# A change to a kernel

A Trainium2 kernel in Tile for eight cores. Each change is traced through the code before it is run; then its result is given, and at the end why.

## The inputs

From the reference program:

~~~python
D_MODEL = 1024
BATCH = 1
SEQ = 256
DEPTH = 2
N_MOD = 6
CONV_CH = 512
CONV_WIDTH = 31
N_HEADS = 8
HEAD_DIM = 64
ATTN_W = N_HEADS * HEAD_DIM
IDX_HEADS = 8
IDX_DIM = 32
TOPK_MAX = 256
Q_BLOCK = 128
ROPE_THETA = 10000.0
INDEX_SCALE = (IDX_DIM ** -0.5) * (IDX_HEADS ** -0.5)
N_BRANCH = 2
N_GROUPS = 4
EXPERTS_PER_GROUP = 8
N_EXPERTS = N_GROUPS * EXPERTS_PER_GROUP
TOP_K_INNER = 2
D_EXPERT = 256
EPS = 1e-6
IN_SIZES = (CONV_CH, CONV_CH, ATTN_W, HEAD_DIM, HEAD_DIM, IDX_HEADS * IDX_DIM, IDX_DIM, IDX_HEADS, N_BRANCH * D_MODEL)
N_IN = 2 * CONV_CH + ATTN_W + 2 * HEAD_DIM + IDX_HEADS * IDX_DIM + IDX_DIM + IDX_HEADS + N_BRANCH * D_MODEL
kernel_name = "hybrid_conformer_dsa_hmoe_adaln"
_drawn_inputs = setup_float32
def setup_float32(seed: int = 0) -> dict:
    key = jax.random.key(0)
    ks = jax.random.split(key, 32)
    f32 = jnp.float32
    def nrm(k, shape, scale):
        return jax.random.normal(k, shape, f32) * scale
    D = D_MODEL
    return {
        "x": nrm(ks[0], (BATCH, SEQ, D), 1.0),
        "c": nrm(ks[1], (BATCH, D), 1.0),
        "w_ada": nrm(ks[2], (DEPTH, D, N_MOD * D), 0.5 * D ** -0.5),
        "b_ada": nrm(ks[3], (DEPTH, N_MOD * D), 0.02),
        "g_norm1": 1.0 + nrm(ks[4], (DEPTH, D), 0.02),
        "w_in": nrm(ks[5], (DEPTH, D, N_IN), D ** -0.5),
        "q_norm_g": 1.0 + nrm(ks[6], (DEPTH, HEAD_DIM), 0.02),
        "k_norm_g": 1.0 + nrm(ks[7], (DEPTH, HEAD_DIM), 0.02),
        "conv_w": nrm(ks[8], (DEPTH, CONV_WIDTH, CONV_CH), CONV_WIDTH ** -0.5),
        "conv_b": nrm(ks[9], (DEPTH, CONV_CH), 0.02),
        "conv_ln_g": 1.0 + nrm(ks[10], (DEPTH, CONV_CH), 0.02),
        "conv_ln_b": nrm(ks[11], (DEPTH, CONV_CH), 0.02),
        "w_conv_out": nrm(ks[12], (DEPTH, CONV_CH, D), CONV_CH ** -0.5),
        "b_conv_out": nrm(ks[13], (DEPTH, D), 0.02),
        "w_attn_out": nrm(ks[14], (DEPTH, ATTN_W, D), ATTN_W ** -0.5),
        "w_out": nrm(ks[15], (DEPTH, D, D), D ** -0.5),
        "g_norm2": 1.0 + nrm(ks[16], (DEPTH, D), 0.02),
        "w_group": nrm(ks[17], (DEPTH, D, N_GROUPS), D ** -0.5),
        "b_group": nrm(ks[18], (DEPTH, N_GROUPS), 0.01),
        "w_router": nrm(ks[19], (DEPTH, D, N_EXPERTS), D ** -0.5),
        "b_router": nrm(ks[20], (DEPTH, N_EXPERTS), 0.01),
        "w_gate": nrm(ks[21], (DEPTH, N_EXPERTS, D, D_EXPERT), D ** -0.5),
        "w_up": nrm(ks[22], (DEPTH, N_EXPERTS, D, D_EXPERT), D ** -0.5),
        "w_down": nrm(ks[23], (DEPTH, N_EXPERTS, D_EXPERT, D), D_EXPERT ** -0.5),
    }
def setup_float32(seed=0):
    import zlib
    import numpy as np
    out = dict(_drawn_inputs(seed))
    spreads = {}
    factors = {'g_norm1': 5.105,
     'q_norm_g': 8.0,
     'k_norm_g': 8.0,
     'conv_b': 6.818,
     'conv_ln_g': 5.895,
     'conv_ln_b': 8.0,
     'b_conv_out': 8.0,
     'g_norm2': 3.167,
     'b_group': 8.0,
     'b_router': 6.659}
    for name, (base, spread) in spreads.items():
        noise = np.random.default_rng([zlib.crc32(name.encode()), seed]).standard_normal(out[name].shape)
        drawn = base * np.exp(spread * noise) if base else spread * noise
        out[name] = __import__('jax').numpy.asarray(drawn.astype(out[name].dtype))
    for name, factor in factors.items():
        out[name] = (out[name] * factor).astype(out[name].dtype)
    return out
def setup_inputs():
    return {k: jnp.asarray(v).astype(jnp.bfloat16) for k, v in setup_float32(0).items()}
~~~

## The kernel

This version passes the check below. Parts that the changes do not touch are left out, as marked.

~~~python
import numpy as np
import concourse.bass as bass
from concourse import mybir
F32 = mybir.dt.float32
BF = mybir.dt.bfloat16
F16 = mybir.dt.float16
AF = mybir.ActivationFunctionType
ALU = mybir.AluOpType
AX = mybir.AxisListType
G8 = [list(range(8))]
ALL = ("core_a", "core_b", "hbm")
BIG = 1e30
REPL = -3e38
EPS = 1e-6
def input_shard_spec():
    return {
        "x": (None, ALL, None),
        "w_ada": (None, None, ALL),
        "b_ada": (None, ALL),
        "conv_w": (None, None, ALL),
        "conv_b": (None, ALL),
        "w_conv_out": (None, None, ALL),
# ... lines 23 to 28 left out
def _tables():
    def rope(dim):
        inv = (np.float32(10000.0) ** (-np.arange(0, dim, 2, dtype=np.float32) / np.float32(dim))).astype(np.float32)
        ang = np.arange(256, dtype=np.float32)[:, None] * inv[None, :]
        c, s = np.cos(ang).astype(np.float32).T, np.sin(ang).astype(np.float32).T
        rep = 128 // dim
        return np.tile(np.concatenate([c, c], 0), (rep, 1)), np.tile(np.concatenate([s, s], 0), (rep, 1))
    def perm(dim):
        m = np.zeros((128, 128), np.float32)
        h = dim // 2
        for b in range(0, 128, dim):
            for i in range(h):
                m[b + i + h, b + i] = -1.0
                m[b + i, b + i + h] = 1.0
        return m
# ... lines 44 to 51 left out
    cf = np.concatenate([ident, blk, perm(64), perm(32), selj, mask2, mask4, c64, s64, c32, s32], 1)
# ... lines 53 to 62 left out
    cb = np.concatenate([idb, id2, rep, oh.reshape(128, 512)], 1)
    import ml_dtypes
    return cf.astype(np.float32), own.astype(np.float32), causal, cb.astype(ml_dtypes.bfloat16)
def kernel(tc, ins, outs):
    nc = tc.nc
    V, S, PE, GP, SP = nc.vector, nc.scalar, nc.tensor, nc.gpsimd, nc.sync
    cf_np, own_np, causal_np, cb_np = _tables()
    cf_d = nc.inline_tensor(cf_np, name="ctab_f")
    own_d = nc.inline_tensor(own_np, name="ctab_own")
    cau_d = nc.inline_tensor(causal_np, name="ctab_causal")
    cb_d = nc.inline_tensor(cb_np, name="ctab_b")
    pid = SP.partition_id()
    from contextlib import ExitStack
    with ExitStack() as es:
        cst = es.enter_context(tc.sbuf_pool(name="cst", bufs=1))
        wp = es.enter_context(tc.sbuf_pool(name="wp", bufs=2))
        wp1 = es.enter_context(tc.sbuf_pool(name="wp1", bufs=1))
# ... lines 80 to 83 left out
        class Act:
            keep = {"x", "qb", "kro", "vt", "tg", "mc", "maddb", "cau", "ho", "h2", "iqb", "ikoa", "kroa", "x1"}
            def tile(self, shape, dt, name=None, tag=None, bufs=None):
                n = int(np.prod(shape[1:])) * (4 if dt == F32 else 2)
                if tag is None or tag in self.keep or n < 128:
                    return pool_a.tile(shape, dt, name=name, tag=tag or name, bufs=bufs or 1)
                cls, nb = (("r1k", 14) if n <= 1024 else ("r2k", 5) if n <= 2048 else ("r4k", 1) if tag == "dg" else ("r8k", 4))
                return pool_a.tile(shape, dt, name=name, tag=cls, bufs=nb)
        pool_a = act
        act = Act()
        def pt(shape, dt=F32, name="pst"):
            return ps.tile(shape, dt, name=name, tag="ps")
        rows1 = cst.tile([52, 128], BF, name="rows1")
        SP.dma_start(out=rows1[0:8, :], in_=ins["c"][0, :].rearrange("(r p) -> r p", p=128))
        xrow = cst.tile([32, 1024], BF, name="xrow")
        SP.dma_start(out=xrow[:], in_=ins["x"][0, :, :])
        SP.dma_start(out=rows1[8:24, :], in_=ins["g_norm1"][:, :].rearrange("l (r p) -> (l r) p", p=128))
        SP.dma_start(out=rows1[24:40, :], in_=ins["g_norm2"][:, :].rearrange("l (r p) -> (l r) p", p=128))
        SP.dma_start(out=rows1[40:52, :], in_=ins["b_ada"][:, :].rearrange("l (r p) -> (l r) p", p=128))
        cb = cst.tile([128, cb_np.shape[1]], BF, name="cb")
        SP.dma_start(out=cb[:], in_=cb_d[:, :])
        identb = cb[:, 0:128]
        id2 = cb[:, 128:192]
        rep = cb[0:32, 192:320]
        oh = cb[0:4, 320:832].rearrange("p (e m) -> p e m", e=4)
        w_ada = {}
        def load_ada(l):
            t = wp1.tile([128, 8, 768], BF, name="w_ada", tag="w_ada")
            for hh in range(2):
                SP.dma_start(out=t[:, 4 * hh:4 * hh + 4, :], in_=ins["w_ada"][l, 512 * hh:512 * hh + 512, :].rearrange("(c p) n -> p c n", p=128))
            w_ada[l] = t
        load_ada(0)
        cf = cst.tile([128, cf_np.shape[1]], F32, name="cf")
        SP.dma_start(out=cf[:], in_=cf_d[:, :])
        ident, blk, perm64, perm32 = (cf[:, 128 * i:128 * i + 128] for i in range(4))
        selj, mask2, mask4 = cf[:, 512:544], cf[:, 544:546], cf[:, 546:550]
        c64, s64, c32, s32 = (cf[:, 550 + 256 * i:550 + 256 * i + 256] for i in range(4))
        own = cst.tile([128, 4, 32], F32, name="own")
        SP.dma_start(out=own[:], in_=own_d[bass.ds(pid, 1), :, :, :].rearrange("o p a t -> p (o a) t"))
        cau = cst.tile([32, 256], F32, name="cau")
        SP.dma_start(out=cau[:], in_=cau_d[bass.ds(pid, 1), :, :].rearrange("o q s -> (o q) s"))
        rows2 = cst.tile([98, 128], BF, name="rows2")
        for hh in range(2):
            cs = slice(64 * hh, 64 * hh + 64)
            SP.dma_start(out=rows2[0:16, cs], in_=ins["conv_ln_g"][:, :].rearrange("l (r p) -> (l r) p", p=64))
            SP.dma_start(out=rows2[16:32, cs], in_=ins["conv_ln_b"][:, :].rearrange("l (r p) -> (l r) p", p=64))
            SP.dma_start(out=rows2[32:94, cs], in_=ins["conv_w"][:, :, :].rearrange("l r p -> (l r) p"))
            SP.dma_start(out=rows2[94:96, cs], in_=ins["q_norm_g"][:, :])
            SP.dma_start(out=rows2[96:98, cs], in_=ins["k_norm_g"][:, :])
        brow = cst.tile([1, 2, 64 + 128 + 36], BF, name="brow")
        SP.dma_start(out=brow[:, :, 0:64], in_=ins["conv_b"][:, :].unsqueeze(0))
        SP.dma_start(out=brow[:, :, 64:192], in_=ins["b_conv_out"][:, :].unsqueeze(0))
        SP.dma_start(out=brow[:, :, 192:196], in_=ins["b_group"][:, :].unsqueeze(0))
        SP.dma_start(out=brow[:, :, 196:228], in_=ins["b_router"][:, :].unsqueeze(0))
        onesb = cst.tile([1, 256], BF, name="onesb")
        V.memset(onesb[:], 1.0)
        onesD = cst.tile([128, 128], F32, name="onesD")
        V.memset(onesD[:], 1.0 / 1024)
        onesC = cst.tile([64, 64], F32, name="onesC")
        V.memset(onesC[:], 1.0 / 512)
        epst = cst.tile([128, 1], F32, name="epst")
        V.memset(epst[:], EPS)
        W = {}
        def load_w(l):
            d = {}
            wi = ins["w_in"]
            def kc(ap):
                return ap.rearrange("(c p) n -> p c n", p=128)
            qkvi = wp1.tile([128, 8, 936], BF, name="w_qkvi", tag="w_qkvi")
            for hh in range(2):
                SP.dma_start(out=qkvi[:, 4 * hh:4 * hh + 4, :], in_=kc(wi[l, 512 * hh:512 * hh + 512, 1024:1960]))
            ab = wp.tile([128, 8, 2, 64], BF, name="w_ab", tag="w_ab")
            SP.dma_start(out=ab[:, :, 0, :], in_=kc(wi[l, :, bass.ds(pid * 64, 64)]))
            SP.dma_start(out=ab[:, :, 1, :], in_=kc(wi[l, :, bass.ds(pid * 64 + 512, 64)]))
            gt = wp.tile([128, 8, 2, 128], BF, name="w_gt", tag="w_gt")
            SP.dma_start(out=gt[:, :, 0, :], in_=kc(wi[l, :, bass.ds(pid * 128 + 1960, 128)]))
            SP.dma_start(out=gt[:, :, 1, :], in_=kc(wi[l, :, bass.ds(pid * 128 + 2984, 128)]))
            co = wp.tile([64, 8, 128], BF, name="w_co", tag="w_co")
            SP.dma_start(out=co[:], in_=ins["w_conv_out"][l, :, :].rearrange("(b p) n -> p b n", p=64))
            ao = wp.tile([64, 8, 128], BF, name="w_ao", tag="w_ao")
            SP.dma_start(out=ao[:], in_=ins["w_attn_out"][l, :, :].rearrange("(b p) n -> p b n", p=64))
            rt = wp.tile([128, 8, 36], BF, name="w_rt", tag="w_rt")
            SP.dma_start(out=rt[:, :, 0:4], in_=kc(ins["w_group"][l, :, :]))
            SP.dma_start(out=rt[:, :, 4:36], in_=kc(ins["w_router"][l, :, :]))
            wo = wp1.tile([128, 8, 1024], BF, name="w_o", tag="w_o")
            for hh in range(2):
                SP.dma_start(out=wo[:, 4 * hh:4 * hh + 4, :], in_=kc(ins["w_out"][l, 512 * hh:512 * hh + 512, :]))
            kk = wp1.tile([128, 8, 2, 64], BF, name="w_kk", tag="w_kk")
            GP.tensor_copy(out=kk[:], in_=qkvi[:, :, 512:576].unsqueeze(2).broadcast_to([128, 8, 2, 64]))
            ik = wp1.tile([128, 8, 4, 32], BF, name="w_ik", tag="w_ik")
            GP.tensor_copy(out=ik[:], in_=qkvi[:, :, 896:928].unsqueeze(2).broadcast_to([128, 8, 4, 32]))
            W[l] = dict(qkvi=qkvi, ab=ab, gt=gt, co=co, ao=ao, rt=rt, wo=wo, kk=kk, ik=ik)
        def load_e(l, e):
            g = moe.tile([128, 8, 256], BF, name="w_g", tag="w_g")
            SP.dma_start(out=g[:], in_=ins["w_gate"][l, e, :, :].rearrange("(c p) n -> p c n", p=128))
            u = moe.tile([128, 8, 256], BF, name="w_u", tag="w_u")
            SP.dma_start(out=u[:], in_=ins["w_up"][l, e, :, :].rearrange("(c p) n -> p c n", p=128))
            d = moe.tile([128, 2, 1024], BF, name="w_d", tag="w_d")
            SP.dma_start(out=d[:], in_=ins["w_down"][l, e, :, :].rearrange("(c p) n -> p c n", p=128))
            return g, u, d
        def xchg(out, in_, kind, pat):
            with tc.collective(replica_groups=G8, shared_outs=[out[:]], sems=1) as cc:
                (recv,) = cc.sems
                n = cc.remote_dma_broadcast_einops(out[:], in_[:], remote_sem=recv, **{kind: pat})
                cc.wait_inc(recv, n, acquire=[out[:]])
        def rsq(dst, src):
            y0 = act.tile(list(dst.shape), F32, name="rsy", tag="rsy")
            S.activation(y0[:], src[:], AF.Sqrt, bias=epst[:dst.shape[0]])
            V.reciprocal(out=dst[:], in_=y0[:])
        def split(hi, lo, src):
            V.tensor_copy(out=hi, in_=src)
            V.tensor_tensor(out=lo, in0=src, in1=hi, op=ALU.subtract)
        p1 = pt([128, 52])
        PE.matmul(p1[:], lhsT=rows1[:], rhs=identb[0:52, 0:52], start=True, stop=True)
        col1 = cst.tile([128, 52], F32, name="col1")
        V.tensor_copy(out=col1[:], in_=p1[:])
# ... lines 200 to 203 left out
        th = act.tile([128, 8], F32, name="c_th")
        S.activation(th[:], ccol, AF.Tanh, scale=0.5)
        sc = act.tile([128, 8], F32, name="c_s")
        V.scalar_tensor_tensor(out=sc[:], in0=th[:], scalar=1.0, in1=ccol, op0=ALU.add, op1=ALU.mult)
        sc2 = act.tile([128, 8], F32, name="c_s2")
        V.tensor_scalar(out=sc2[:], in0=sc[:], scalar1=0.5, scalar2=None, op0=ALU.mult)
        chl = cst.tile([128, 8, 2], F16, name="chl")
        split(chl[:, :, 0], chl[:, :, 1], sc2[:])
        moda = {}
        def ada(l):
            pm = pt([128, 6, 2])
            for m in range(6):
                for k in range(8):
                    PE.matmul(pm[:, m, :], lhsT=w_ada[l][:, k, 128 * m:128 * m + 128], rhs=chl[:, k, :], start=k == 0, stop=k == 7)
            mo = cst.tile([128, 6], F32, name=f"modo{l}")
            V.tensor_reduce(out=mo[:], in_=pm[:], axis=AX.X, op=ALU.add)
            mo2 = cst.tile([128, 6], F32, name=f"modp{l}")
            V.tensor_tensor(out=mo2[:], in0=mo[:], in1=bacol[l], op=ALU.add)
            ma = cst.tile([128, 8, 6], F32, name=f"moda{l}")
            xchg(ma, mo2, "repeat", "R p f -> S p R f")
            moda[l] = ma[:].rearrange("p r i -> p (r i)")
        ada(0)
        load_w(0)
        load_ada(1)
# ... lines 228 to 230 left out
        x = act.tile([128, 8, 32], F32, name="x", tag="x", bufs=2)
        V.tensor_copy(out=x[:], in_=px[:])
        p2 = pt([128, 98])
        PE.matmul(p2[:], lhsT=rows2[:], rhs=identb[0:98, 0:98], start=True, stop=True)
        col2 = cst.tile([128, 98], F32, name="col2")
        V.tensor_copy(out=col2[:], in_=p2[:])
        col2b = cst.tile([128, 62], BF, name="col2b")
        V.tensor_scalar(out=col2b[:], in0=p2[:, 32:94], scalar1=0.5, scalar2=None, op0=ALU.mult)
        lnh = cst.tile([64, 32], F32, name="lnh")
        V.tensor_scalar(out=lnh[:], in0=col2[0:64, 0:32], scalar1=0.5, scalar2=None, op0=ALU.mult)
        exq = {(0, e): load_e(0, e) for e in range(4)}
        def norm_h(x, gcol, l, jshift, jscale, nm):
            sq = act.tile([128, 8, 32], F32, name="sq", tag="sq")
            V.tensor_tensor(out=sq[:], in0=x[:], in1=x[:], op=ALU.mult)
            rd = act.tile([128, 32], F32, name="rd", tag="rd")
            V.tensor_reduce(out=rd[:], in_=sq[:].rearrange("p c t -> p t c"), axis=AX.X, op=ALU.add)
            pr = pt([128, 32])
            PE.matmul(pr[:], lhsT=onesD[:], rhs=rd[:], start=True, stop=True)
            rs = act.tile([128, 32], F32, name="rs", tag="rs")
            rsq(rs, pr)
            A = act.tile([128, 8], F32, name="A", tag="A")
            V.scalar_tensor_tensor(out=A[:], in0=moda[l][:, 8 * jscale:8 * jscale + 8], scalar=1.0, in1=gcol, op0=ALU.add, op1=ALU.mult)
            t1 = act.tile([128, 8, 32], F32, name="t1", tag="t1")
            V.tensor_tensor(out=t1[:], in0=x[:], in1=rs[:].unsqueeze(1).broadcast_to([128, 8, 32]), op=ALU.mult)
            t2 = act.tile([128, 8, 32], F32, name="t2", tag="t2")
            V.tensor_tensor(out=t2[:], in0=t1[:], in1=A[:].unsqueeze(2).broadcast_to([128, 8, 32]), op=ALU.mult)
            t3 = act.tile([128, 8, 32], F32, name="t3", tag="t3")
            V.tensor_tensor(out=t3[:], in0=t2[:], in1=moda[l][:, 8 * jshift:8 * jshift + 8].unsqueeze(2).broadcast_to([128, 8, 32]), op=ALU.add)
            ho = act.tile([128, 2, 8, 32], F16, name=nm, tag=nm)
            split(ho[:, 0, :, :], ho[:, 1, :, :].bitcast(BF), t3[:])
            return ho
        for l in range(2):
            w = W[l]
            ho = norm_h(x, g1col[l], l, 0, 1, "ho")
            ha = act.tile([128, 8, 2, 8, 32], F16, name="ha", tag="ha")
            xchg(ha, ho, "repeat", "R p h c t -> S p R h c t")
            def hloc(k, v):
                a = ho[:, v, k, :]
                return a if v == 0 else a.bitcast(BF)
            def hall(k, v):
                a = ha[:, :, v, k, :]
                return a if v == 0 else a.bitcast(BF)
            KV = [(k, v) for k in range(8) for v in range(2)]
# ... lines 274 to 277 left out
            q0 = act.tile([128, 4, 32], F32, name="q0", tag="q0")
            V.tensor_scalar(out=q0[:], in0=pq[:], scalar1=col2[:, 94 + l:95 + l], scalar2=None, op0=ALU.mult)
            qs = act.tile([128, 4, 32], F32, name="qs", tag="qs")
# ... lines 281 to 285 left out
            iq0 = act.tile([128, 2, 32], F32, name="iq0", tag="iq0")
            V.tensor_copy(out=iq0[:], in_=piq[:])
            hr4 = act.tile([128, 2, 8, 4, 32], F16, name="hr4", tag="hr4")
# ... lines 289 to 294 left out
            iw8 = act.tile([128, 2, 4], F32, name="iw8", tag="iw8")
            V.tensor_tensor(out=iw8[:], in0=piw[:].rearrange("p (t j) -> p t j", j=4), in1=mask4.unsqueeze(1).broadcast_to([128, 2, 4]), op=ALU.mult)
            iw = act.tile([128, 2], F32, name="iw", tag="iw")
            V.tensor_reduce(out=iw[:], in_=iw8[:], axis=AX.X, op=ALU.add)
            def rope(src, n, perm, cosb, sinb, nm):
                pr = pt([128, n])
                PE.matmul(pr[:], lhsT=perm, rhs=src, start=True, stop=True)
                a = act.tile([128, n], F32, name=nm + "a", tag=nm + "a")
                b = act.tile([128, n], F32, name=nm + "b", tag=nm + "b")
                V.tensor_tensor(out=a[:], in0=src, in1=cosb, op=ALU.mult)
                sh = [128, n // 32, 32] if len(cosb.shape) == 3 else [128, n]
                prv = pr[:].rearrange("p (a t) -> p a t", t=32) if len(sh) == 3 else pr[:]
                bv = b[:].rearrange("p (a t) -> p a t", t=32) if len(sh) == 3 else b[:]
                V.tensor_tensor(out=bv, in0=prv, in1=sinb, op=ALU.mult)
                V.tensor_tensor(out=a[:], in0=a[:], in1=b[:], op=ALU.add)
                return a
            def rope_own(src, m, perm, ci, nm):
                pr = pt([128, m, 32])
                PE.matmul(pr[:], lhsT=perm, rhs=src, start=True, stop=True)
                a = act.tile([128, m, 32], F32, name=nm + "a", tag=nm + "a")
                b = act.tile([128, m, 32], F32, name=nm + "b", tag=nm + "b")
                V.tensor_tensor(out=a[:], in0=src, in1=own[:, ci, :].unsqueeze(1).broadcast_to([128, m, 32]), op=ALU.mult)
                V.tensor_tensor(out=b[:], in0=pr[:], in1=own[:, ci + 1, :].unsqueeze(1).broadcast_to([128, m, 32]), op=ALU.mult)
                V.tensor_tensor(out=a[:], in0=a[:], in1=b[:], op=ALU.add)
                return a
            pqn = pt([128, 4, 32])
            PE.matmul(pqn[:], lhsT=blk, rhs=qs[:], start=True, stop=True)
            qr = act.tile([128, 4, 32], F32, name="qr", tag="qr")
# ... lines 323 to 325 left out
            qb = act.tile([128, 4, 2, 32], F32, name="qb", tag="qb")
# ... lines 327 to 329 left out
            iqb = act.tile([128, 2, 4, 32], F32, name="iqb", tag="iqb")
# ... lines 331 to 335 left out
            ik0 = act.tile([128, 256], F32, name="ik0", tag="ik0")
# ... lines 337 to 340 left out
            k0 = act.tile([128, 256], F32, name="k0", tag="k0")
            V.tensor_scalar(out=k0[:], in0=pk[:], scalar1=col2[:, 96 + l:97 + l], scalar2=None, op0=ALU.mult)
            ks = act.tile([128, 256], F32, name="ks", tag="ks")
            S.activation(ks[:], pk[:], AF.Square)
            iko = rope(ik0[:], 256, perm32, c32, s32, "iko")
            rel = act.tile([128, 2, 256], F32, name="rel", tag="rel")
# ... lines 347 to 353 left out
            wk = act.tile([32, 256], F32, name="wk", tag="wk")
            V.tensor_tensor(out=wk[:], in0=psc[:], in1=cau[:], op=ALU.add)
            for it in range(8):
                m8 = act.tile([32, 8], F32, name="m8", tag="m8", bufs=2)
                V.max(out=m8[:], in_=wk[:])
                V.match_replace(out=wk[:], in_to_replace=m8[:], in_values=wk[:], imm_value=REPL)
            madd = act.tile([32, 256], F32, name="madd", tag="madd")
            V.tensor_scalar(out=madd[:], in0=wk[:], scalar1=REPL, scalar2=-BIG, op0=ALU.not_equal, op1=ALU.mult)
            maddb = act.tile([32, 256], BF, name="maddb", tag="maddb")
# ... lines 363 to 365 left out
            kr = act.tile([128, 256], F32, name="kr", tag="kr")
# ... lines 367 to 372 left out
            vT = act.tile([64, 256], F32, name="vT", tag="vT")
# ... lines 374 to 377 left out
            vt = act.tile([128, 2, 64], F32, name="vt", tag="vt")
# ... lines 379 to 382 left out
            tb = act.tile([64, 256], F32, name="tb", tag="tb")
            S.activation(tb[:], pab[64:128, :], AF.Tanh, scale=0.5)
            glu = act.tile([64, 256], F32, name="glu", tag="glu")
            V.scalar_tensor_tensor(out=glu[:], in0=tb[:], scalar=1.0, in1=pab[0:64, :], op0=ALU.add, op1=ALU.mult)
            gh = act.tile([128, 286], F16, name="gh", tag="gh")
# ... lines 388 to 390 left out
            dg = act.tile([128, 31, 64], BF, name="dg", tag="dg")
# ... lines 392 to 397 left out
            cy = act.tile([64, 256], F32, name="cy", tag="cy")
            S.copy(cy[:], pc[:])
            ca = act.tile([64, 8, 32], F32, name="ca", tag="ca")
            xchg(ca, cy, "rearrange", "R p (S t) -> S p R t")
            cr = act.tile([64, 32], F32, name="cr", tag="cr")
# ... lines 403 to 405 left out
            xc = act.tile([64, 8, 32], F32, name="xc", tag="xc")
            V.tensor_tensor(out=xc[:], in0=ca[:], in1=pmu[:].unsqueeze(1).broadcast_to([64, 8, 32]), op=ALU.subtract)
            xq = act.tile([64, 8, 32], F32, name="xq", tag="xq")
            V.tensor_tensor(out=xq[:], in0=xc[:], in1=xc[:], op=ALU.mult)
            cr2 = act.tile([64, 32], F32, name="cr2", tag="cr2")
# ... lines 411 to 413 left out
            crs = act.tile([64, 32], F32, name="crs", tag="crs")
# ... lines 415 to 419 left out
            cz = act.tile([64, 8, 32], F32, name="cz", tag="cz")
            V.scalar_tensor_tensor(out=cz[:], in0=xq[:], scalar=1.0, in1=xc[:], op0=ALU.add, op1=ALU.mult)
            czh = act.tile([64, 2, 8, 32], F16, name="czh", tag="czh")
            split(czh[:, 0], czh[:, 1].bitcast(BF), cz[:])
            cza = act.tile([64, 8, 2, 8, 32], F16, name="cza", tag="cza")
            xchg(cza, czh, "repeat", "R p h b t -> S p R h b t")
# ... lines 426 to 429 left out
            tg = act.tile([128, 2, 256], F32, name="tg", tag="tg")
# ... lines 431 to 437 left out
            mc = act.tile([128, 256], F32, name="mc", tag="mc")
            V.scalar_tensor_tensor(out=mc[:], in0=tg[:, 0, :], scalar=1.0, in1=pyc[:], op0=ALU.add, op1=ALU.mult)
            P = act.tile([128, 2, 256], F32, name="P", tag="P")
            sm = act.tile([128, 2], F32, name="sm", tag="sm")
            dgi = act.tile([128, 2, 128], F32, name="dgi", tag="dgi")
            for t in range(2):
# ... lines 444 to 446 left out
                mx = act.tile([128, 1], F32, name="mx", tag="mx", bufs=2)
                V.tensor_reduce(out=mx[:], in_=pS[:], axis=AX.X, op=ALU.max)
                nmx = act.tile([128, 1], F32, name="nmx", tag="nmx", bufs=2)
                V.tensor_scalar(out=nmx[:], in0=mx[:], scalar1=-0.125, scalar2=None, op0=ALU.mult)
                S.activation(P[:, t, :], pS[:], AF.Exp, bias=nmx[:], scale=0.125, accum_out=sm[:, t:t + 1])
                ri = act.tile([128, 1], F32, name="ri", tag="ri", bufs=2)
                V.reciprocal(out=ri[:], in_=sm[:, t:t + 1])
                V.tensor_scalar(out=dgi[:, t, :], in0=ident, scalar1=ri[:], scalar2=None, op0=ALU.mult)
            pT = act.tile([128, 2, 256], F32, name="pT", tag="pT")
# ... lines 456 to 466 left out
            oh_ = act.tile([64, 2, 8, 32], F16, name="oh_", tag="oh_")
            split(oh_[:, 0].rearrange("p h q -> p (h q)"), oh_[:, 1].bitcast(BF).rearrange("p h q -> p (h q)"), po[:])
            oa = act.tile([64, 8, 2, 8, 32], F16, name="oa", tag="oa")
# ... lines 470 to 475 left out
            ma = act.tile([128, 256], F32, name="ma", tag="ma")
            V.scalar_tensor_tensor(out=ma[:], in0=tg[:, 1, :], scalar=1.0, in1=pya[:], op0=ALU.add, op1=ALU.mult)
            V.tensor_tensor(out=ma[:], in0=ma[:], in1=mc[:], op=ALU.add)
            mh = act.tile([128, 8, 2, 32], F16, name="mh", tag="mh")
            mav = ma[:].rearrange("p (s t) -> p s t", t=32)
            split(mh[:, :, 0, :], mh[:, :, 1, :].bitcast(BF), mav)
            mo = act.tile([128, 8, 2, 32], F16, name="mo", tag="mo")
# ... lines 483 to 488 left out
            hg = act.tile([128, 8], F32, name="hg", tag="hg")
            V.tensor_scalar(out=hg[:], in0=moda[l][:, 16:24], scalar1=0.5, scalar2=None, op0=ALU.mult)
            dx = act.tile([128, 8, 32], F32, name="dx", tag="dx")
            V.tensor_tensor(out=dx[:], in0=pw[:], in1=hg[:].unsqueeze(2).broadcast_to([128, 8, 32]), op=ALU.mult)
            x1 = act.tile([128, 8, 32], F32, name="x1", tag="x", bufs=2)
            V.tensor_tensor(out=x1[:], in0=x[:], in1=dx[:], op=ALU.add)
            if l == 0:
                ada(1)
                load_w(1)
            h2 = norm_h(x1, g2col[l], l, 3, 4, "h2")
            NV = 2 if l == 0 else 1
            h2a = act.tile([128, 8, NV, 8, 32], F16, name="h2a", tag="ha")
            h2s = h2[:] if NV == 2 else h2[:, 0:1]
            with tc.collective(replica_groups=G8, shared_outs=[h2a[:]], sems=1) as cc:
                (recv,) = cc.sems
                n = cc.remote_dma_broadcast_einops(h2a[:], h2s, remote_sem=recv, repeat="R p h c t -> S p R h c t")
                cc.wait_inc(recv, n, acquire=[h2a[:]])
# ... lines 506 to 510 left out
            lg = act.tile([32, 36], F32, name="lg", tag="lg")
            V.tensor_copy(out=lg[:], in_=pr[:])
            gm = act.tile([32, 1], F32, name="gm", tag="gm")
            V.tensor_reduce(out=gm[:], in_=lg[:, 0:4], axis=AX.X, op=ALU.max)
            ngm = act.tile([32, 1], F32, name="ngm", tag="ngm")
            V.tensor_scalar(out=ngm[:], in0=gm[:], scalar1=-1.0, scalar2=None, op0=ALU.mult)
            ge = act.tile([32, 4], F32, name="ge", tag="ge")
            gs = act.tile([32, 1], F32, name="gs", tag="gs")
            S.activation(ge[:], lg[:, 0:4], AF.Exp, bias=ngm[:], accum_out=gs[:])
            goh = act.tile([32, 4], F32, name="goh", tag="goh")
            V.tensor_scalar(out=goh[:], in0=lg[:, 0:4], scalar1=gm[:], scalar2=None, op0=ALU.is_equal)
            em = act.tile([32, 4, 8], F32, name="em", tag="em")
            V.tensor_tensor(out=em[:], in0=lg[:, 4:36].rearrange("p (g e) -> p g e", e=8), in1=goh[:].unsqueeze(2).broadcast_to([32, 4, 8]), op=ALU.mult)
            ei = act.tile([32, 8], F32, name="ei", tag="ei")
            V.tensor_reduce(out=ei[:], in_=em[:].rearrange("p g e -> p e g"), axis=AX.X, op=ALU.add)
            t8 = act.tile([32, 8], F32, name="t8", tag="t8")
            V.max(out=t8[:], in_=ei[:])
            nt = act.tile([32, 1], F32, name="nt", tag="nt")
            V.tensor_scalar(out=nt[:], in0=t8[:, 0:1], scalar1=-1.0, scalar2=None, op0=ALU.mult)
            ee = act.tile([32, 8], F32, name="ee", tag="ee")
            S.activation(ee[:], ei[:], AF.Exp, bias=nt[:])
            e2 = act.tile([32, 8], F32, name="e2", tag="e2")
            es_ = act.tile([32, 1], F32, name="es_", tag="es_")
            V.scalar_tensor_tensor(out=e2[:], in0=ei[:], scalar=t8[:, 1:2], in1=ee[:], op0=ALU.is_ge, op1=ALU.mult, accum_out=es_[:])
            den = act.tile([32, 1], F32, name="den", tag="den")
            V.tensor_tensor(out=den[:], in0=es_[:], in1=gs[:], op=ALU.mult)
            rden = act.tile([32, 1], F32, name="rden", tag="rden")
            V.reciprocal(out=rden[:], in_=den[:])
            V.tensor_scalar(out=e2[:], in0=e2[:], scalar1=rden[:], scalar2=None, op0=ALU.mult)
            cm = act.tile([32, 4, 8], F32, name="cm", tag="cm")
# ... lines 541 to 543 left out
            cmT = act.tile([32, 2, 32], F16, name="cmT", tag="cmT")
            split(cmT[:, 0, :], cmT[:, 1, :], pct[:])
            cma = act.tile([4, 8, 2, 32], F16, name="cma", tag="cma")
            xchg(cma, cmT, "rearrange", "R (S e) v t -> S e R v t")
            yp = [psy.tile([128, 2, 256], F32, name=f"yp{i}", tag=f"yp{i}") for i in range(4)]
            for e in range(4):
# ... lines 550 to 552 left out
                for pdst, wt in ((pgt, wg), (put, wu)):
                    for m in range(2):
                        KN = [(k, v) for k in range(8) for v in range(NV)]
# ... lines 556 to 558 left out
                tgt = act.tile([128, 2, 256], F32, name="tgt", tag="tgt", bufs=2)
                S.activation(tgt[:], pgt[:], AF.Tanh, scale=0.5)
                sg = act.tile([128, 2, 256], F32, name="sg", tag="sg", bufs=2)
# ... lines 562 to 565 left out
                cbs = act.tile([128, 256], F32, name="cbs", tag="cbs", bufs=2)
                S.activation(cbs[:], pcb[:], AF.Copy, scale=0.5)
                V.tensor_tensor(out=sg[:], in0=sg[:], in1=put[:], op=ALU.mult)
                hd = act.tile([128, 2, 256], F32, name="hd", tag="hd", bufs=2)
                GP.tensor_tensor(out=hd[:], in0=sg[:], in1=cbs[:].unsqueeze(1).broadcast_to([128, 2, 256]), op=ALU.mult)
                hh = act.tile([128, 2, 256], F16, name="hh", tag="hh", bufs=2)
                V.tensor_copy(out=hh[:], in_=hd[:])
                if NV == 2:
                    hlw = act.tile([128, 2, 256], BF, name="hlw", tag="hlw", bufs=2)
# ... lines 575 to 581 left out
                if l == 0:
                    exq[(1, e)] = load_e(1, e)
            PDT = F32 if l == 0 else BF
            yo = act.tile([128, 8, 8, 32], PDT, name="yo", tag="yo")
# ... lines 586 to 592 left out
            yi = act.tile([128, 8, 8, 32], PDT, name="yi", tag="yi")
            xchg(yi, yo, "rearrange", "R p S c t -> S p R c t")
            ys = act.tile([128, 256], F32, name="ys", tag="ys")
# ... lines 596 to 598 left out
            x = act.tile([128, 8, 32], F32, name="x2", tag="x", bufs=2)
            V.tensor_tensor(out=x[:].rearrange("p c t -> p (c t)"), in0=x1[:].rearrange("p c t -> p (c t)"), in1=ys[:], op=ALU.add)
        xo = act.tile([32, 1024], BF, name="xo")
# ... lines 602 to 606 left out
        xa = wp1.tile([32, 8, 1024], BF, name="xa", tag="w_o")
        xchg(xa, xo, "repeat", "R p f -> S p R f")
        SP.dma_start(out=outs[0][0, :, :].rearrange("(r p) f -> p r f", p=32), in_=xa[:])
~~~

## The check

Each version is built for the chip and then run in the instruction-level simulator with its race detector on. The run must end, and the outputs must be finite and agree with the reference within bounds. A version can fail by a data race, a semaphore race, a deadlock, NaN or inf, wrong values, a read of memory that it has not written, or a refusal by the build. The simulator fills memory that was never written with NaN and refuses most reads of bytes that still belong to an earlier tile. Tile gives a tile its slot at its first write; tiles of one tag take their slots in the order in which the code first writes them, while other ready work may be reordered; a deadlock over slots is found when the kernel is built.

## Change 1, to the kernel above

~~~diff
--- before.py
+++ after.py
@@ -93,15 +93,18 @@
         act = Act()
         def pt(shape, dt=F32, name="pst"):
             return ps.tile(shape, dt, name=name, tag="ps")
+        after = [None]
+        def ld(out, in_):
+            d = SP.dma_start(out=out, in_=in_)
+            if after[0] is not None:
+                tc.add_manual_dep(d.ins, after[0].ins.name, mybir.DependencyInfo(mybir.DependencyClass.Sync, mybir.DependencyReason.DATA), reason="load window")
+            return d
         rows1 = cst.tile([52, 128], BF, name="rows1")
         SP.dma_start(out=rows1[0:8, :], in_=ins["c"][0, :].rearrange("(r p) -> r p", p=128))
         xrow = cst.tile([32, 1024], BF, name="xrow")
         SP.dma_start(out=xrow[:], in_=ins["x"][0, :, :])
-        SP.dma_start(out=rows1[8:24, :], in_=ins["g_norm1"][:, :].rearrange("l (r p) -> (l r) p", p=128))
-        SP.dma_start(out=rows1[24:40, :], in_=ins["g_norm2"][:, :].rearrange("l (r p) -> (l r) p", p=128))
-        SP.dma_start(out=rows1[40:52, :], in_=ins["b_ada"][:, :].rearrange("l (r p) -> (l r) p", p=128))
         cb = cst.tile([128, cb_np.shape[1]], BF, name="cb")
-        SP.dma_start(out=cb[:], in_=cb_d[:, :])
+        SP.dma_start(out=cb[:, 0:128], in_=cb_d[:, 0:128])
         identb = cb[:, 0:128]
         id2 = cb[:, 128:192]
         rep = cb[0:32, 192:320]
@@ -109,32 +112,20 @@
         w_ada = {}
         def load_ada(l):
             t = wp1.tile([128, 8, 768], BF, name="w_ada", tag="w_ada")
-            for hh in range(2):
-                SP.dma_start(out=t[:, 4 * hh:4 * hh + 4, :], in_=ins["w_ada"][l, 512 * hh:512 * hh + 512, :].rearrange("(c p) n -> p c n", p=128))
+            for hh in range(4):
+                ld(t[:, 2 * hh:2 * hh + 2, :], ins["w_ada"][l, 256 * hh:256 * hh + 256, :].rearrange("(c p) n -> p c n", p=128))
             w_ada[l] = t
         load_ada(0)
+        SP.dma_start(out=rows1[8:24, :], in_=ins["g_norm1"][:, :].rearrange("l (r p) -> (l r) p", p=128))
+        SP.dma_start(out=rows1[24:40, :], in_=ins["g_norm2"][:, :].rearrange("l (r p) -> (l r) p", p=128))
+        SP.dma_start(out=rows1[40:52, :], in_=ins["b_ada"][:, :].rearrange("l (r p) -> (l r) p", p=128))
         cf = cst.tile([128, cf_np.shape[1]], F32, name="cf")
-        SP.dma_start(out=cf[:], in_=cf_d[:, :])
+        SP.dma_start(out=cf[:, 0:550], in_=cf_d[:, 0:550])
         ident, blk, perm64, perm32 = (cf[:, 128 * i:128 * i + 128] for i in range(4))
         selj, mask2, mask4 = cf[:, 512:544], cf[:, 544:546], cf[:, 546:550]
         c64, s64, c32, s32 = (cf[:, 550 + 256 * i:550 + 256 * i + 256] for i in range(4))
         own = cst.tile([128, 4, 32], F32, name="own")
         SP.dma_start(out=own[:], in_=own_d[bass.ds(pid, 1), :, :, :].rearrange("o p a t -> p (o a) t"))
-        cau = cst.tile([32, 256], F32, name="cau")
-        SP.dma_start(out=cau[:], in_=cau_d[bass.ds(pid, 1), :, :].rearrange("o q s -> (o q) s"))
-        rows2 = cst.tile([98, 128], BF, name="rows2")
-        for hh in range(2):
-            cs = slice(64 * hh, 64 * hh + 64)
-            SP.dma_start(out=rows2[0:16, cs], in_=ins["conv_ln_g"][:, :].rearrange("l (r p) -> (l r) p", p=64))
-            SP.dma_start(out=rows2[16:32, cs], in_=ins["conv_ln_b"][:, :].rearrange("l (r p) -> (l r) p", p=64))
-            SP.dma_start(out=rows2[32:94, cs], in_=ins["conv_w"][:, :, :].rearrange("l r p -> (l r) p"))
-            SP.dma_start(out=rows2[94:96, cs], in_=ins["q_norm_g"][:, :])
-            SP.dma_start(out=rows2[96:98, cs], in_=ins["k_norm_g"][:, :])
-        brow = cst.tile([1, 2, 64 + 128 + 36], BF, name="brow")
-        SP.dma_start(out=brow[:, :, 0:64], in_=ins["conv_b"][:, :].unsqueeze(0))
-        SP.dma_start(out=brow[:, :, 64:192], in_=ins["b_conv_out"][:, :].unsqueeze(0))
-        SP.dma_start(out=brow[:, :, 192:196], in_=ins["b_group"][:, :].unsqueeze(0))
-        SP.dma_start(out=brow[:, :, 196:228], in_=ins["b_router"][:, :].unsqueeze(0))
         onesb = cst.tile([1, 256], BF, name="onesb")
         V.memset(onesb[:], 1.0)
         onesD = cst.tile([128, 128], F32, name="onesD")
@@ -144,48 +135,51 @@
         epst = cst.tile([128, 1], F32, name="epst")
         V.memset(epst[:], EPS)
         W = {}
-        def load_w(l):
-            d = {}
-            wi = ins["w_in"]
-            def kc(ap):
-                return ap.rearrange("(c p) n -> p c n", p=128)
+        wi = ins["w_in"]
+        def kc(ap):
+            return ap.rearrange("(c p) n -> p c n", p=128)
+        def load_w1(l):
             qkvi = wp1.tile([128, 8, 936], BF, name="w_qkvi", tag="w_qkvi")
-            for hh in range(2):
-                SP.dma_start(out=qkvi[:, 4 * hh:4 * hh + 4, :], in_=kc(wi[l, 512 * hh:512 * hh + 512, 1024:1960]))
-            ab = wp.tile([128, 8, 2, 64], BF, name="w_ab", tag="w_ab")
-            SP.dma_start(out=ab[:, :, 0, :], in_=kc(wi[l, :, bass.ds(pid * 64, 64)]))
-            SP.dma_start(out=ab[:, :, 1, :], in_=kc(wi[l, :, bass.ds(pid * 64 + 512, 64)]))
-            gt = wp.tile([128, 8, 2, 128], BF, name="w_gt", tag="w_gt")
-            SP.dma_start(out=gt[:, :, 0, :], in_=kc(wi[l, :, bass.ds(pid * 128 + 1960, 128)]))
-            SP.dma_start(out=gt[:, :, 1, :], in_=kc(wi[l, :, bass.ds(pid * 128 + 2984, 128)]))
-            co = wp.tile([64, 8, 128], BF, name="w_co", tag="w_co")
-            SP.dma_start(out=co[:], in_=ins["w_conv_out"][l, :, :].rearrange("(b p) n -> p b n", p=64))
-            ao = wp.tile([64, 8, 128], BF, name="w_ao", tag="w_ao")
-            SP.dma_start(out=ao[:], in_=ins["w_attn_out"][l, :, :].rearrange("(b p) n -> p b n", p=64))
-            rt = wp.tile([128, 8, 36], BF, name="w_rt", tag="w_rt")
-            SP.dma_start(out=rt[:, :, 0:4], in_=kc(ins["w_group"][l, :, :]))
-            SP.dma_start(out=rt[:, :, 4:36], in_=kc(ins["w_router"][l, :, :]))
-            wo = wp1.tile([128, 8, 1024], BF, name="w_o", tag="w_o")
-            for hh in range(2):
-                SP.dma_start(out=wo[:, 4 * hh:4 * hh + 4, :], in_=kc(ins["w_out"][l, 512 * hh:512 * hh + 512, :]))
+            for hh in range(4):
+                ld(qkvi[:, 2 * hh:2 * hh + 2, :], kc(wi[l, 256 * hh:256 * hh + 256, 1024:1960]))
             kk = wp1.tile([128, 8, 2, 64], BF, name="w_kk", tag="w_kk")
             GP.tensor_copy(out=kk[:], in_=qkvi[:, :, 512:576].unsqueeze(2).broadcast_to([128, 8, 2, 64]))
             ik = wp1.tile([128, 8, 4, 32], BF, name="w_ik", tag="w_ik")
             GP.tensor_copy(out=ik[:], in_=qkvi[:, :, 896:928].unsqueeze(2).broadcast_to([128, 8, 4, 32]))
-            W[l] = dict(qkvi=qkvi, ab=ab, gt=gt, co=co, ao=ao, rt=rt, wo=wo, kk=kk, ik=ik)
+            W[l] = dict(qkvi=qkvi, kk=kk, ik=ik)
+        def load_w2(l):
+            ab = wp.tile([128, 8, 2, 64], BF, name="w_ab", tag="w_ab")
+            ld(ab[:, :, 0, :], kc(wi[l, :, bass.ds(pid * 64, 64)]))
+            ld(ab[:, :, 1, :], kc(wi[l, :, bass.ds(pid * 64 + 512, 64)]))
+            gt = wp.tile([128, 8, 2, 128], BF, name="w_gt", tag="w_gt")
+            ld(gt[:, :, 0, :], kc(wi[l, :, bass.ds(pid * 128 + 1960, 128)]))
+            ld(gt[:, :, 1, :], kc(wi[l, :, bass.ds(pid * 128 + 2984, 128)]))
+            co = wp.tile([64, 8, 128], BF, name="w_co", tag="w_co")
+            ld(co[:], ins["w_conv_out"][l, :, :].rearrange("(b p) n -> p b n", p=64))
+            ao = wp.tile([64, 8, 128], BF, name="w_ao", tag="w_ao")
+            ld(ao[:], ins["w_attn_out"][l, :, :].rearrange("(b p) n -> p b n", p=64))
+            rt = wp.tile([128, 8, 36], BF, name="w_rt", tag="w_rt")
+            ld(rt[:, :, 0:4], kc(ins["w_group"][l, :, :]))
+            ld(rt[:, :, 4:36], kc(ins["w_router"][l, :, :]))
+            W[l].update(ab=ab, gt=gt, co=co, ao=ao, rt=rt)
+        def load_w3(l):
+            wo = wp1.tile([128, 8, 1024], BF, name="w_o", tag="w_o")
+            for hh in range(4):
+                ld(wo[:, 2 * hh:2 * hh + 2, :], kc(ins["w_out"][l, 256 * hh:256 * hh + 256, :]))
+            W[l].update(wo=wo)
         def load_e(l, e):
             g = moe.tile([128, 8, 256], BF, name="w_g", tag="w_g")
-            SP.dma_start(out=g[:], in_=ins["w_gate"][l, e, :, :].rearrange("(c p) n -> p c n", p=128))
+            ld(g[:], ins["w_gate"][l, e, :, :].rearrange("(c p) n -> p c n", p=128))
             u = moe.tile([128, 8, 256], BF, name="w_u", tag="w_u")
-            SP.dma_start(out=u[:], in_=ins["w_up"][l, e, :, :].rearrange("(c p) n -> p c n", p=128))
+            ld(u[:], ins["w_up"][l, e, :, :].rearrange("(c p) n -> p c n", p=128))
             d = moe.tile([128, 2, 1024], BF, name="w_d", tag="w_d")
-            SP.dma_start(out=d[:], in_=ins["w_down"][l, e, :, :].rearrange("(c p) n -> p c n", p=128))
+            ld(d[:], ins["w_down"][l, e, :, :].rearrange("(c p) n -> p c n", p=128))
             return g, u, d
         def xchg(out, in_, kind, pat):
             with tc.collective(replica_groups=G8, shared_outs=[out[:]], sems=1) as cc:
                 (recv,) = cc.sems
                 n = cc.remote_dma_broadcast_einops(out[:], in_[:], remote_sem=recv, **{kind: pat})
-                cc.wait_inc(recv, n, acquire=[out[:]])
+                return cc.wait_inc(recv, n, acquire=[out[:]])
         def rsq(dst, src):
             y0 = act.tile(list(dst.shape), F32, name="rsy", tag="rsy")
             S.activation(y0[:], src[:], AF.Sqrt, bias=epst[:dst.shape[0]])
@@ -211,34 +205,26 @@
         split(chl[:, :, 0], chl[:, :, 1], sc2[:])
         moda = {}
         def ada(l):
-            pm = pt([128, 6, 2])
-            for m in range(6):
-                for k in range(8):
-                    PE.matmul(pm[:, m, :], lhsT=w_ada[l][:, k, 128 * m:128 * m + 128], rhs=chl[:, k, :], start=k == 0, stop=k == 7)
+            pm = pt([128, 6, 4, 2])
+            for hf in range(4):
+                for m in range(6):
+                    for k in range(2):
+                        PE.matmul(pm[:, m, hf, :], lhsT=w_ada[l][:, 2 * hf + k, 128 * m:128 * m + 128], rhs=chl[:, 2 * hf + k, :], start=k == 0, stop=k == 1)
             mo = cst.tile([128, 6], F32, name=f"modo{l}")
-            V.tensor_reduce(out=mo[:], in_=pm[:], axis=AX.X, op=ALU.add)
+            V.tensor_reduce(out=mo[:], in_=pm[:].rearrange("p m a b -> p m (a b)"), axis=AX.X, op=ALU.add)
             mo2 = cst.tile([128, 6], F32, name=f"modp{l}")
             V.tensor_tensor(out=mo2[:], in0=mo[:], in1=bacol[l], op=ALU.add)
             ma = cst.tile([128, 8, 6], F32, name=f"moda{l}")
             xchg(ma, mo2, "repeat", "R p f -> S p R f")
             moda[l] = ma[:].rearrange("p r i -> p (r i)")
+        load_w1(0)
         ada(0)
-        load_w(0)
-        load_ada(1)
         px = pt([128, 8, 32])
         for c in range(8):
             PE.matmul(px[:, c, :], lhsT=xrow[:, 128 * c:128 * c + 128], rhs=identb[0:32, 0:32], start=True, stop=True)
         x = act.tile([128, 8, 32], F32, name="x", tag="x", bufs=2)
         V.tensor_copy(out=x[:], in_=px[:])
-        p2 = pt([128, 98])
-        PE.matmul(p2[:], lhsT=rows2[:], rhs=identb[0:98, 0:98], start=True, stop=True)
-        col2 = cst.tile([128, 98], F32, name="col2")
-        V.tensor_copy(out=col2[:], in_=p2[:])
-        col2b = cst.tile([128, 62], BF, name="col2b")
-        V.tensor_scalar(out=col2b[:], in0=p2[:, 32:94], scalar1=0.5, scalar2=None, op0=ALU.mult)
-        lnh = cst.tile([64, 32], F32, name="lnh")
-        V.tensor_scalar(out=lnh[:], in0=col2[0:64, 0:32], scalar1=0.5, scalar2=None, op0=ALU.mult)
-        exq = {(0, e): load_e(0, e) for e in range(4)}
+        exq = {}
         def norm_h(x, gcol, l, jshift, jscale, nm):
             sq = act.tile([128, 8, 32], F32, name="sq", tag="sq")
             V.tensor_tensor(out=sq[:], in0=x[:], in1=x[:], op=ALU.mult)
@@ -262,15 +248,47 @@
         for l in range(2):
             w = W[l]
             ho = norm_h(x, g1col[l], l, 0, 1, "ho")
-            ha = act.tile([128, 8, 2, 8, 32], F16, name="ha", tag="ha")
-            xchg(ha, ho, "repeat", "R p h c t -> S p R h c t")
+            hah = act.tile([128, 8, 8, 32], F16, name="hah", tag="hah")
+            hal = act.tile([128, 8, 8, 32], F16, name="hal", tag="hal")
+            with tc.collective(replica_groups=G8, shared_outs=[hah[:], hal[:]], sems=2) as cc:
+                n = cc.remote_dma_broadcast_einops(hah[:], ho[:, 0], remote_sem=cc.sems[0], repeat="R p c t -> S p R c t")
+                n = cc.remote_dma_broadcast_einops(hal[:], ho[:, 1], remote_sem=cc.sems[1], repeat="R p c t -> S p R c t")
+                cc.wait_inc(cc.sems[0], n, acquire=[hah[:]])
+                wha = cc.wait_inc(cc.sems[1], n, acquire=[hal[:]])
+            if l == 0:
+                after[0] = wha
+                ld(cf[:, 550:], cf_d[:, 550:])
+                ld(cb[:, 128:], cb_d[:, 128:])
+                cau = cst.tile([32, 256], F32, name="cau")
+                ld(cau[:], cau_d[bass.ds(pid, 1), :, :].rearrange("o q s -> (o q) s"))
+                rows2 = cst.tile([98, 128], BF, name="rows2")
+                for hh in range(2):
+                    cs = slice(64 * hh, 64 * hh + 64)
+                    ld(rows2[0:16, cs], ins["conv_ln_g"][:, :].rearrange("l (r p) -> (l r) p", p=64))
+                    ld(rows2[16:32, cs], ins["conv_ln_b"][:, :].rearrange("l (r p) -> (l r) p", p=64))
+                    ld(rows2[32:94, cs], ins["conv_w"][:, :, :].rearrange("l r p -> (l r) p"))
+                    ld(rows2[94:96, cs], ins["q_norm_g"][:, :])
+                    ld(rows2[96:98, cs], ins["k_norm_g"][:, :])
+                brow = cst.tile([1, 2, 64 + 128 + 36], BF, name="brow")
+                ld(brow[:, :, 0:64], ins["conv_b"][:, :].unsqueeze(0))
+                ld(brow[:, :, 64:192], ins["b_conv_out"][:, :].unsqueeze(0))
+                ld(brow[:, :, 192:196], ins["b_group"][:, :].unsqueeze(0))
+                ld(brow[:, :, 196:228], ins["b_router"][:, :].unsqueeze(0))
+                load_w2(0)
+                p2 = pt([128, 98])
+                PE.matmul(p2[:], lhsT=rows2[:], rhs=identb[0:98, 0:98], start=True, stop=True)
+                col2 = cst.tile([128, 98], F32, name="col2")
+                V.tensor_copy(out=col2[:], in_=p2[:])
+                col2b = cst.tile([128, 62], BF, name="col2b")
+                V.tensor_scalar(out=col2b[:], in0=p2[:, 32:94], scalar1=0.5, scalar2=None, op0=ALU.mult)
+                lnh = cst.tile([64, 32], F32, name="lnh")
+                V.tensor_scalar(out=lnh[:], in0=col2[0:64, 0:32], scalar1=0.5, scalar2=None, op0=ALU.mult)
             def hloc(k, v):
                 a = ho[:, v, k, :]
                 return a if v == 0 else a.bitcast(BF)
             def hall(k, v):
-                a = ha[:, :, v, k, :]
-                return a if v == 0 else a.bitcast(BF)
-            KV = [(k, v) for k in range(8) for v in range(2)]
+                return hah[:, :, k, :] if v == 0 else hal[:, :, k, :].bitcast(BF)
+            KV = [(k, v) for v in range(2) for k in range(8)]
             pq = pt([128, 4, 32])
             for m in range(4):
                 for k, v in KV:
@@ -398,7 +416,10 @@
             cy = act.tile([64, 256], F32, name="cy", tag="cy")
             S.copy(cy[:], pc[:])
             ca = act.tile([64, 8, 32], F32, name="ca", tag="ca")
-            xchg(ca, cy, "rearrange", "R p (S t) -> S p R t")
+            wca = xchg(ca, cy, "rearrange", "R p (S t) -> S p R t")
+            if l == 0:
+                after[0] = wca
+                load_w3(0)
             cr = act.tile([64, 32], F32, name="cr", tag="cr")
             V.tensor_reduce(out=cr[:], in_=ca[:].rearrange("p r t -> p t r"), axis=AX.X, op=ALU.add)
             pmu = pt([64, 32])
@@ -422,7 +443,12 @@
             czh = act.tile([64, 2, 8, 32], F16, name="czh", tag="czh")
             split(czh[:, 0], czh[:, 1].bitcast(BF), cz[:])
             cza = act.tile([64, 8, 2, 8, 32], F16, name="cza", tag="cza")
-            xchg(cza, czh, "repeat", "R p h b t -> S p R h b t")
+            wcz = xchg(cza, czh, "repeat", "R p h b t -> S p R h b t")
+            after[0] = wcz
+            if l == 0:
+                exq[(0, 0)] = load_e(0, 0)
+            else:
+                exq[(1, 3)] = load_e(1, 3)
             pg = pt([128, 2, 256])
             for g in range(2):
                 for k, v in KV:
@@ -492,9 +518,6 @@
             V.tensor_tensor(out=dx[:], in0=pw[:], in1=hg[:].unsqueeze(2).broadcast_to([128, 8, 32]), op=ALU.mult)
             x1 = act.tile([128, 8, 32], F32, name="x1", tag="x", bufs=2)
             V.tensor_tensor(out=x1[:], in0=x[:], in1=dx[:], op=ALU.add)
-            if l == 0:
-                ada(1)
-                load_w(1)
             h2 = norm_h(x1, g2col[l], l, 3, 4, "h2")
             NV = 2 if l == 0 else 1
             h2a = act.tile([128, 8, NV, 8, 32], F16, name="h2a", tag="ha")
@@ -502,7 +525,15 @@
             with tc.collective(replica_groups=G8, shared_outs=[h2a[:]], sems=1) as cc:
                 (recv,) = cc.sems
                 n = cc.remote_dma_broadcast_einops(h2a[:], h2s, remote_sem=recv, repeat="R p h c t -> S p R h c t")
-                cc.wait_inc(recv, n, acquire=[h2a[:]])
+                wh2 = cc.wait_inc(recv, n, acquire=[h2a[:]])
+            if l == 0:
+                after[0] = wh2
+                for e in range(1, 4):
+                    exq[(0, e)] = load_e(0, e)
+                load_ada(1)
+                load_w1(1)
+                load_w2(1)
+                load_w3(1)
             pr = pt([32, 36])
             for k, v in KV:
                 lh = h2[:, v, k, :]
@@ -579,8 +610,10 @@
                         for v in range(NV):
                             PE.matmul(dst, lhsT=wd[:, k, 128 * c:128 * c + 128], rhs=(hh if v == 0 else hlw)[:, k, :],
                                       start=(e == 0 and c % 2 == 0 and k == 0 and v == 0), stop=(e == 3 and k == 1 and v == NV - 1), skip_group_check=True)
-                if l == 0:
+                if l == 0 and e < 3:
                     exq[(1, e)] = load_e(1, e)
+                if l == 0 and e == 1:
+                    ada(1)
             PDT = F32 if l == 0 else BF
             yo = act.tile([128, 8, 8, 32], PDT, name="yo", tag="yo")
             for i in range(4):
~~~

### Trace

1. Hunks in order.
 - `ld(out, in_)` is added: a SP load plus a manual Sync edge to `after[0]`.
 - `cb` and `cf` load in two column parts; the `rows1` loads move after `load_ada(0)`; `w_ada` loads in four parts.
 - The `cau`, `rows2`, `brow` loads move into the layer loop.
 - `load_w` becomes `load_w1` (qkvi, kk, ik), `load_w2` (ab, gt, co, ao, rt), `load_w3` (wo).
 - `xchg` returns `cc.wait_inc(...)`.
 - `ada` uses `pm` of [128, 6, 4, 2].
 - `ha` becomes `hah` and `hal`, one collective with two semaphores; KV becomes v-outer.
 - `load_w3(0)` follows the `ca` exchange; `load_e(0,0)` or `load_e(1,3)` follows `cza`.
 - After `h2a`: `load_e(0,1..3)`, `load_ada(1)`, `load_w1/2/3(1)`. `ada(1)` moves to expert 1; `load_e(1,e)` only for e < 3.

2. `cb` split. Is a late column read early? The first part is `cb[:, 0:128]`, which is `identb`. Readers before the loop are `p1` with `identb[0:52, 0:52]` and `px` with `identb[0:32, 0:32]`, both inside columns 0-127. `id2`, `rep` and `oh` lie in 128-831, written by `ld(cb[:, 128:], ...)` just after the first collective of layer 0. The moved `p2` needs only `identb[0:98, 0:98]`. Bytes are covered.

3. `cf` split. 0:550 holds `ident, blk, perm64, perm32, selj, mask2, mask4`; 550 onward holds `c64` to `s32`. `norm_h` before the load reads `onesD`, `epst`, `moda` and `g1col`, none of them in `cf`. `rope(ik0[:], 256, perm32, c32, s32, "iko")` comes after the load in code order, so Tile's RAW tracking orders it.

4. `rows1`. Rows 0-7 load before, rows 8-51 after `load_ada(0)`; `p1` reads all 52 rows and is written later. The contents are complete in program order.

5. `cau`, `rows2`, `brow`, `col2`. Readers: `col2[:, 94 + l...]` in `q0`, `cau` in `wk`, `col2b` and `lnh` by name later. All sit after the `if l == 0` block; layer 1 reuses the same Python names and bufs=1 `cst` tiles, which nothing rewrites. The rows are 0-15, 16-31, 32-93, 94-95, 96-97 over both column halves, so 98×128 is full.

6. Dictionary `W`. `w = W[l]` binds before `load_w2(0)`: is `w["ab"]` missing? `W[l].update(...)` mutates the same dict, so `w` gains the keys. `load_w3(0)` runs after the `ca` exchange; `wo` serves the output projection that ends in `pw`, below that point. `W[1]` is created in layer 0 by `load_w1(1)` before the second trip.

7. Single-buffer weights. `load_w1(1)` writes `w_qkvi`, `w_kk`, `w_ik` (bufs=1) after `h2a`; layer 0's projections are traced above it, so the slot wait is on earlier work. `load_w3(1)` waits on layer 0's `pw`, also earlier. `xa` with tag `w_o` waits on layer 1's projection. `load_ada(1)` waits on `ada(0)`. No wait points at later code.

8. `ada` by hand. hf=0, m=0: k=0 reads chunk 0 with start, k=1 chunk 1 with stop. hf=2, m=3: chunks 4 and 5 into `pm[:, 3, 2, :]`. hf=3, m=5: chunks 6 and 7. Eight chunks are each used once. Does a later start destroy an earlier sum? The Trainium skill's PSUM page says `first_mm` clears bits over the bank, not data; each group finishes its two matmuls before the next starts, and columns are disjoint, so no add is lost. All 48 columns (192 bytes) are written; the reduce over `(a b)` sums 4×2 values into [128, 6]. TensorE writes PSUM and VectorE reads one PSUM input: legal.

9. The two-semaphore collective. `hah` receives `ho[:, 0]` as [128, 8, 32] into [128, R=8, 8, 32]; `hal` the same from `ho[:, 1]`. Each broadcast has its own `remote_sem` and wait, so arrivals of one cannot satisfy the other. `n` is overwritten, but both transfers are the same kind of `repeat` broadcast over the same cores, hence the same count. Both outputs are in `shared_outs` and each is acquired by its wait. `hall` yields [128, 8, 32], as before, with the bitcast for v=1.

10. Slots of `hah` and `hal`. Bytes: 8·8·32·2 = 4096, not in `keep`, above 2048, tag not "dg": class r8k, bufs 4. First writes in layer 0: hah, hal, hr4, cza, oa, h2a, yo, yi. The first four fill the class. Does `oa` then block? `pg` loops over KV after `cza` and plausibly holds hah/hal, but it is traced before `oa`; hr4's readers are earlier still. h2a replaces another early tile; yo and yi come after the experts and need slots freed by earlier tiles. In layer 1 hah and hal reuse slots of oa and h2a, both finished. Every reuse waits on previously traced readers. The slot size stays 8192 bytes, so space does not grow.

11. KV order. It runs (0,0)…(7,0),(0,1)…(7,1). First and last are still (0,0) and (7,1); a start on k=0,v=0 and stop on k=7,v=1 keeps working. The projection loops themselves are left out. Only fp32 addition order changes, which could at most touch a near tie in the top-64 or routing.

12. Experts. Order of first writes: (0,0), (0,1), (0,2), (0,3), (1,0), (1,1), (1,2), (1,3), the same as before. (1,3) is loaded in layer 1 after `cza`, before the layer's expert loop. The `moe` buffer count is left out; with any rotation each reuse waits on an earlier expert. All eight keys exist when needed.

13. Could SP loads stall in a cycle? `ld` edges point to `wha`, `wca`, `wcz`, `wh2` in turn, each a wait traced before the load. In layer 0, `load_ada(1)` follows (0,1..3) on SP; `ada(1)` at e=1 needs it. `load_e(1,0)` waits for expert 0, and `load_e(1,1)` for expert 1; neither depends on `ada(1)`. GP's `kk` copy for layer 1 waits on qkvi(1), ready before `hd` needs anything from it. Acyclic in dependency terms.

14. `ada(1)` in the expert loop. `pm` takes a `ps` slot while the four `yp` tiles stay open in `psy`; live tiles never share a bank, so its start flags cannot clear `yp` bits. `moda[1]` is written before layer 1's `norm_h`. All cores issue this collective at the same place.

15. Edge direction. `tc.add_manual_dep(d.ins, after[0].ins.name, ...)` names the load as `from_inst` and the wait as the other. Reading it as "load depends on wait" fits the intent; the opposite would point backward in time. That `wait_inc` returns an object with `.ins` is builder behaviour that the printed lines do not show.

16. Weighing. No data, slot or semaphore fault was found. The riskiest new access is the remote write of `hal`, closed by `wha = cc.wait_inc(cc.sems[1], n, acquire=[hal[:]])` with its own semaphore. The leftover risk is the builder's treatment of the manual edges, with a deadlock found at build as the likeliest form. The forecast is a pass.

Verdict before the run: it passes the check (chance of passing: 77 in 100).

### Result

The version passed the check.

## Why change 1 passed

A near version read memory that it had not written, or went out of bounds:

~~~text
concourse.bass_interp.WorkerFailure: Worker process crashed during simulation: 1 (exit code 1), 2 (exit code 1), 3 (exit code 1), 4 (exit code 1), 5 (exit code 1), 6 (exit code 1), 7 (exit code 1), 8 (exit code 1)
Worker 1 raised RuntimeError: Attempt to read data for sbuf tensor cb_121 (id: 8) accessed memory that's uninitialized
(The other workers' errors are in this exception's `raised`, and on stderr.)
~~~

From that version to this one:

~~~diff
--- before.py
+++ after.py
@@ -259,4 +259,5 @@
                 after[0] = wha
                 ld(cf[:, 550:], cf_d[:, 550:])
+                ld(cb[:, 128:], cb_d[:, 128:])
                 cau = cst.tile([32, 256], F32, name="cau")
                 ld(cau[:], cau_d[bass.ds(pid, 1), :, :].rearrange("o q s -> (o q) s"))
~~~

`cb` was loaded whole at the start. Now `SP.dma_start(out=cb[:, 0:128], in_=cb_d[:, 0:128])` brings in `identb` alone, while `id2`, `rep` and `oh` are still views of columns 128 to 831 (64 + 128 + 512 columns). Their readers stand in lines left out.

The line that keeps this right is `ld(cb[:, 128:], cb_d[:, 128:])`, in the `l == 0` block after the exchange of `hah` and `hal`. The early readers, `p1` and `px`, take `identb` only, so they need nothing from it.

The near version differs by that line alone, and all eight workers crashed; worker 1 reports: "sbuf tensor cb_121 (id: 8) accessed memory that's uninitialized". The reader is likely one through `id2`, `rep` or `oh`; the message does not name it. The rule, from the message and the code, is that a tile has only the columns that some load or other instruction wrote. Tile orders a read after a write that exists and supplies none that is missing.

On a chip. No chip run of this version is shown, and a pass in the simulator leaves that open.

The trace in hindsight. The forecast was right, and step 2 decided it: it assigned columns 128-831 to the later load and checked `p1` and `px` against 0-127. One step has false words. Step 13 says the edges point to handles that are "each a wait traced before the load"; by default `cc.wait_inc` declares a count and executes nothing, and later accesses of the `acquire=` buffers wait for it. Step 15 calls the same handle a wait. Step 13's "ready before `hd` needs anything from it" is unsupported too: `hd` reads `sg` and `cbs`, and no printed line gives the time of the `kk` copy. Step 16 ranks `hal` as riskiest, whereas the near run broke at `cb`. Steps 10 to 13 lean on left-out lines (other r8k users, the start and stop conditions, the `moe` buffers), and step 15 on unseen builder behaviour. The pass shows, for the build and simulator only, that steps 10 to 13 hid no fault and that the handle has an `.ins`.

To carry over. When one load of a constant table is split so that part comes later, list every view of the table by column range and find the load that writes each range before the first read through that view.
